# A change to a kernel

A Trainium2 kernel in Tile for eight cores. Each change is traced through the code before it is run; then its result is given, and at the end why.

## The inputs

From the reference program:

~~~python
D_MODEL = 1024
BATCH = 1
SEQ = 512
DEPTH = 1
ATTN_HEADS = 8
HEAD_DIM = 64
ATTN_WIDTH = ATTN_HEADS * HEAD_DIM
MOBA_BLOCK = 256
MOBA_TOPK = 3
MOBA_QCHUNK = 128
REL_BUCKETS = 32
REL_MAX_DISTANCE = 2048
GMLP_WIDTH = D_MODEL // 2
GMLP_GROUPS = 8
GMLP_GROUP_DIM = GMLP_WIDTH // GMLP_GROUPS
GMLP_CHUNK = 128
PEER_HEADS = 8
PEER_NKEYS = 128
PEER_EXPERTS = PEER_NKEYS * PEER_NKEYS
PEER_QDIM = 128
PEER_HALF = PEER_QDIM // 2
PEER_TOPK = 16
PEER_TOKCHUNK = 128
IN_WIDTH = 3 * ATTN_WIDTH + 2 * GMLP_WIDTH + 2 * D_MODEL
NORM_EPS = 1e-6
NEG_INF = -1e30
kernel_name = "hybrid_moba_gmlp_peer_block"
_drawn_inputs = setup_float32
def setup_float32(seed: int = 0) -> dict:
    key = jax.random.key(0)
    ks = jax.random.split(key, 24)
    f32 = jnp.float32
    L = DEPTH
    def nrm(k, shape, scale):
        return jax.random.normal(k, shape, f32) * scale
    return {
        "x": nrm(ks[0], (BATCH, SEQ, D_MODEL), 1.0),
        "c": nrm(ks[1], (BATCH, D_MODEL), 1.0),
        "ada_w": nrm(ks[2], (L, D_MODEL, 6 * D_MODEL), 0.5 * D_MODEL ** -0.5),
        "ada_b": nrm(ks[3], (L, 6 * D_MODEL), 0.02),
        "pre_g1": 1.0 + nrm(ks[4], (L, D_MODEL), 0.02),
        "post_g1": 1.0 + nrm(ks[5], (L, D_MODEL), 0.02),
        "w_in": nrm(ks[6], (L, D_MODEL, IN_WIDTH), D_MODEL ** -0.5),
        "gmlp_ln_g": 1.0 + nrm(ks[7], (L, GMLP_WIDTH), 0.02),
        "gmlp_ln_b": nrm(ks[8], (L, GMLP_WIDTH), 0.02),
        "gmlp_w_s": nrm(ks[9], (L, GMLP_GROUPS, GMLP_CHUNK, GMLP_CHUNK), GMLP_CHUNK ** -0.5),
        "gmlp_b_s": 1.0 + nrm(ks[10], (L, GMLP_GROUPS, GMLP_CHUNK), 0.02),
        "rel_bias": nrm(ks[11], (REL_BUCKETS, ATTN_HEADS), 0.5),
        "w_branch_attn": nrm(ks[12], (L, ATTN_WIDTH, D_MODEL), ATTN_WIDTH ** -0.5),
        "w_branch_gmlp": nrm(ks[13], (L, GMLP_WIDTH, D_MODEL), GMLP_WIDTH ** -0.5),
        "w_out": nrm(ks[14], (L, D_MODEL, D_MODEL), D_MODEL ** -0.5),
        "pre_g2": 1.0 + nrm(ks[15], (L, D_MODEL), 0.02),
        "post_g2": 1.0 + nrm(ks[16], (L, D_MODEL), 0.02),
        "peer_w_query": nrm(ks[17], (L, D_MODEL, PEER_HEADS * PEER_QDIM), D_MODEL ** -0.5),
        "peer_sub_keys": nrm(ks[18], (L, 2, PEER_NKEYS, PEER_HALF), PEER_HALF ** -0.5),
        "peer_u": nrm(ks[19], (L, PEER_EXPERTS, D_MODEL), D_MODEL ** -0.5),
        "peer_v": nrm(ks[20], (L, PEER_EXPERTS, D_MODEL), D_MODEL ** -0.5),
    }
def setup_float32(seed=0):
    import zlib
    import numpy as np
    out = dict(_drawn_inputs(seed))
    spreads = {}
    factors = {'gmlp_ln_g': 3.466, 'gmlp_ln_b': 3.648, 'gmlp_b_s': 2.87, 'post_g2': 8.0}
    for name, (base, spread) in spreads.items():
        noise = np.random.default_rng([zlib.crc32(name.encode()), seed]).standard_normal(out[name].shape)
        drawn = base * np.exp(spread * noise) if base else spread * noise
        out[name] = jnp.asarray(drawn.astype(out[name].dtype))
    for name, factor in factors.items():
        out[name] = (out[name] * factor).astype(out[name].dtype)
    return out
def setup_inputs():
    return {k: jnp.asarray(v).astype(jnp.bfloat16) for k, v in setup_float32(0).items()}
~~~

## The kernel

This version passes the check below. Parts that the changes do not touch are left out, as marked.

~~~python
import numpy as np
import ml_dtypes
from concourse import mybir
import concourse.bass as bass
BF = mybir.dt.bfloat16
F16 = mybir.dt.float16
F32 = mybir.dt.float32
I32 = mybir.dt.int32
AF = mybir.ActivationFunctionType
OP = mybir.AluOpType
AX = mybir.AxisListType
E8 = ("core_a", "core_b", "hbm")
GRP = [list(range(8))]
EPS = 1e-6
BREAKS = list(range(17)) + [22, 30, 40, 54, 73, 99, 134, 182, 246, 332, 450]
CANDS = ((0, 1, 16), (1, 1, 8), (2, 2, 5), (4, 4, 3), (8, 8, 1))
def input_shard_spec():
    return {
        "x": (None, E8, None),
        "c": (None, E8),
        "ada_w": (None, E8, None),
        "rel_bias": (None, E8),
        "gmlp_ln_g": (None, E8),
        "gmlp_ln_b": (None, E8),
        "gmlp_w_s": (None, E8, None, None),
        "gmlp_b_s": (None, E8, None),
        "peer_u": (None, E8, None),
        "peer_v": (None, E8, None),
    }
def _consts():
    bf = ml_dtypes.bfloat16
    ident = np.eye(128)
    flip = np.eye(128)[::-1]
    triu = np.triu(np.ones((128, 128)))
    stk = np.concatenate([np.eye(64), np.eye(64)], 0)
    iota = np.tile(np.arange(128)[None], (128, 1))
    oneh = np.zeros((128, 640))
    for n in range(640):
        rel = 511 - n
        if rel < 0:
            oneh[32, n] = -1e30
        else:
            b = max(i for i, s in enumerate(BREAKS) if s <= rel)
            oneh[b, n] = 1.0
    c1 = np.ascontiguousarray(ident).astype(bf)
    c2 = np.concatenate([flip, triu, stk, iota, oneh], 1).astype(bf)
    kidx = np.tile(np.arange(128)[None], (128, 1))
    code = np.tile(np.arange(54)[None], (128, 1))
    ci = np.concatenate([kidx, code], 1).astype(np.int32)
    blk = np.kron(np.eye(16), np.ones((8, 8))).astype(np.float32)
    return c1, c2, ci, blk
def kernel(tc, ins, outs):
    nc = tc.nc
    V, A, P, T, S = nc.vector, nc.scalar, nc.gpsimd, nc.tensor, nc.sync
    c1, c2, ci, cb = _consts()
    d1 = nc.inline_tensor(c1, "cst1")
    d2 = nc.inline_tensor(c2, "cst2")
    d3 = nc.inline_tensor(ci, "cst3")
    d4 = nc.inline_tensor(cb, "cst4")
    with tc.sbuf_pool(name="sb", bufs=1) as sb, tc.psum_pool(name="ps", bufs=8) as ps, \
            tc.sbuf_pool(name="t4", bufs=3) as p4, tc.sbuf_pool(name="t8", bufs=2) as p8, \
            tc.sbuf_pool(name="u8", bufs=4) as pu:
        ET = mybir.EngineType
        with tc.manual_schedule():
            _n = [0]
            def bank(dt=F32):
                _n[0] += 1
                return ps.tile([128, 512 if dt == F32 else 1024], dt, tag="bk", name=f"bk{_n[0]}")
            def tl(shape, dt, name, tag=None):
                if tag:
                    return sb.tile(shape, dt, name=name, tag=tag)
                return sb.tile(shape, dt, name=name)
            def t4(name, dt=F32, shape=(128, 1024)):
                return p4.tile(list(shape), dt, name=name, tag="t4")
            def exch(dst, src, name, gates=(), **kw):
                with tc.collective(replica_groups=GRP, shared_outs=[dst], sems=1, stream=name) as cc:
                    cc.remote_dma_broadcast_einops(dst, src, remote_sem=cc.sems[0], **kw)
                    for gd, gsrc in gates:
                        P.tensor_copy(gd, gsrc)
                    cc.wait_inc(cc.sems[0], 16, acquire=[dst])
            HEADX = dict(rearrange="R (p a) S f -> S (R p) a f", sizes={"a": 4, "p": 16})
            A2A = dict(rearrange="R p S f -> S p R f")
            AG = dict(repeat="R p f -> S p R f")
            AGT = dict(repeat="R p a t -> S p a (R t)")
            cT = tl([128, 1], BF, "cT")
            ident = tl([128, 128], BF, "ident")
            va = tl([56, 128], BF, "va")
            vb = tl([24, 128], BF, "vb")
            def rows(n):
                return ins[n].rearrange("o (a p) -> (o a) p", p=128)
            ada1 = t4("ada1", BF, (128, 2048))
            xo = tl([64, 1024], BF, "xo", "xo")
            A.dma_start(out=cT[:], in_=ins["c"].rearrange("o p -> p o"))
            for hf in range(2):
                S.dma_start(out=ada1[:, 1024 * hf:1024 * hf + 1024], in_=ins["ada_w"][0][:, 1024 * hf:1024 * hf + 1024])
            S.dma_start(out=xo[:], in_=ins["x"][0])
            S.dma_start(out=ident[:], in_=d1[:, :])
            A.preload_act_table_set("exp_and_others")
            S.dma_start(out=va[8:56, :], in_=rows("ada_b"))
# ... lines 100 to 102 left out
            wi = tl([128, 8, 576], BF, "wi", "wi")
            w_in = ins["w_in"][0]
            cst = tl([128, 1088], BF, "cst")
            S.dma_start(out=cst[:], in_=d2[:, :])
            ws = tl([128, 128], BF, "ws")
            bs = tl([1, 128], BF, "bs")
            S.dma_start(out=bs[:], in_=ins["gmlp_b_s"][0, 0:1, :])
            pid = nc.sync.partition_id()
            def ldwi(c0, o0, n):
                S.dma_start(out=wi[:, :, o0:o0 + n], in_=w_in[:, bass.ds(pid * n + c0, n)].rearrange("(a p) n -> p a n", p=128))
            for s in (2, 4, 0, 1):
                ldwi(512 * s, 64 * s, 64)
            lb = tl([1, 64], BF, "lb")
            S.dma_start(out=lb[:], in_=ins["gmlp_ln_b"][0:1, :])
            lgb = tl([128, 64], BF, "lgb")
            skd = tl([128, 2, 64], BF, "skd")
            ksti = tl([128, 182], I32, "ksti")
            blk = tl([128, 128], F32, "blk")
            kidx, code = ksti[:, 0:128], ksti[:, 128:182]
            flip, triu, stk = cst[:, 0:128], cst[:, 128:256], cst[:, 256:320]
            iota, oneh = cst[:, 320:448], cst[0:33, 448:1088]
            ones = tl([128, 128], BF, "ones")
            V.memset(ones[:], 1.0)
            epsc = tl([128, 1], F32, "epsc")
            V.memset(epsc[:], EPS)
            nhalf = tl([128, 8], F32, "nhalf")
            V.memset(nhalf[:], -0.5)
            qbd = tl([128, 8, 2, 128], F16, "qbd")
            P.memset(qbd[:], 0.0)
            bd = tl([128, 3, 128], BF, "bd")
            P.memset(bd[:], 0.0)
            def bc8(x):
                return x.unsqueeze(2).to_broadcast([128, 8, 64])
            def v3(x):
                return x.rearrange("p (a t) -> p a t", a=8)
            def sumsq(sq):
                pr_ = bank()
                for kt in range(8):
                    T.matmul(pr_[:, 0:64], ones[:], sq[:, kt, :], start=kt == 0, stop=kt == 7)
                return pr_[:, 0:64]
            def rsq(ms, name):
                ln = tl([128, 64], F32, name + "ln", "lnt")
                A.activation(ln[:], ms, AF.Ln, bias=epsc[:, 0:1], scale=1.0 / 1024)
                r = tl([128, 64], F32, name + "r")
                A.activation(r[:], ln[:], AF.Exp, scale=-0.5)
                return r[:].unsqueeze(1).to_broadcast([128, 8, 64])
            def modmm(w, cts):
                pm = bank()
                for k, ct in enumerate(cts):
                    T.matmul(pm[:, 2 * k:2 * k + 2], w[:, 128 * ct:128 * ct + 128], chl[:], start=True, stop=True)
                return pm
            def modout(pm, nct, name):
                mo = tl([128, nct], F32, name + "o")
                V.tensor_reduce(mo[:], pm[:, 0:2 * nct].rearrange("p (c t) -> p c t", t=2), AX.X, OP.add)
                return mo, None if name == "mdb" else tl([128, 8, nct], F32, name + "g")
            def modin(mod, mg, vsl):
                V.tensor_reduce(mod, mg[:].rearrange("p r c -> p c r"), AX.X, OP.add)
                V.tensor_tensor(mod, mod, vsl, OP.add)
            th = tl([128, 1], F32, "th")
            A.activation(th[:], cT[:], AF.Tanh, scale=0.5)
            A.preload_act_table_set("natural_log_exp_and_others")
            A.dma_start(out=rb[0:32, :], in_=ins["rel_bias"][:, :])
            A.dma_start(out=ws[:], in_=ins["gmlp_w_s"][0, 0])
            cnd = tl([128, 1], F32, "cnd")
            V.scalar_tensor_tensor(cnd[:], th[:], 1.0, cT[:], OP.add, OP.mult)
            chl = tl([128, 2], F16, "chl")
            V.tensor_scalar(chl[:, 0:1], cnd[:], 0.5, None, OP.mult)
# ... lines 170 to 177 left out
            hT = p8.tile([128, 8, 512], F16, name="hT", tag="t8")
# ... lines 179 to 196 left out
            def warm(n):
                pwm = bank()
                for _ in range(n):
                    T.matmul(pwm[:], ones[:], cst[:, 0:512], start=True, stop=True)
# ... lines 201 to 213 left out
            scr = nc.dram_tensor("lscr", [1, 640], BF)
# ... lines 215 to 241 left out
            ada2 = p8.tile([128, 4096], BF, name="ada2", tag="t8")
            us = [pu.tile([128, 4, 1024], BF, name=f"u{i}", tag="u8") for i in range(4)]
            def ldwb(i):
                S.dma_start(out=wb[i][:], in_=ins[("w_branch_attn", "w_branch_gmlp")[i]][0].rearrange("(q a) n -> q a n", a=4))
            def ldw(w, n, i0, i1):
                S.dma_start(out=w[:, i0:i1], in_=ins[n][0, 128 * i0:128 * i1, :].rearrange("(a p) n -> p a n", p=128))
            def ldwq(i):
                S.dma_start(out=wq[i][:], in_=ins["peer_w_query"][0, 512 * i:512 * i + 512, :].rearrange("(a p) n -> p a n", p=128))
            def ldu(i):
                if i == 0:
                    S.dma_start(out=us[i][:], in_=ins["peer_u"][0, 512 * i:512 * i + 512, :].rearrange("(a p) d -> p a d", p=128))
                    return
                for b in range(4):
                    S.dma_start(out=us[i][32 * b:32 * b + 32].rearrange("e a (g c) -> e (a g) c", g=4),
                                in_=ins["peer_u"][0, 512 * i:512 * i + 512, 256 * b:256 * b + 256].rearrange("(g e) c -> e g c", e=32))
            def lduh(i, h):
                S.dma_start(out=us[i][:, 2 * h:2 * h + 2],
                            in_=ins["peer_u"][0, 512 * i:512 * i + 512, :].rearrange("(a p) d -> p a d", p=128)[:, 2 * h:2 * h + 2])
            def ldwbh(i, h):
                S.dma_start(out=wb[i][:, 2 * h:2 * h + 2],
                            in_=ins[("w_branch_attn", "w_branch_gmlp")[i]][0].rearrange("(q a) n -> q a n", a=4)[:, 2 * h:2 * h + 2])
# ... lines 263 to 266 left out
            for hf in range(2):
                ycc.wait_inc(ycc.sems[7 + hf], 16, acquire=[hT[:, 4 * hf:4 * hf + 4]])
            S.dma_start(out=eb[:], in_=bass.AP(tensor=scr[0:1, :].tensor, offset=0, ap=[[1, 128], [1, 512]]))
            ldwi(512 * 3, 64 * 3, 64)
# ... lines 271 to 303 left out
            P.tensor_copy(wb[0][0:1, 0, 0:1], st[0:1, 0, 0:1])
            ycc.wait_inc(ycc.sems[6], 16, acquire=[stg[:]])
            ldwb(0)
            def ldada(c0, c1):
                S.dma_start(out=ada2[:, c0:c1], in_=ins["ada_w"][0][:, 2048 + c0:2048 + c1])
            ldada(0, 3072)
# ... lines 310 to 323 left out
            def zumm(k0, k1):
                for kt in range(k0, k1):
                    T.matmul(pzu[0:64, :], wi[:, kt, 192:256], hT[:, kt, :], start=kt == 0, stop=kt == 7)
# ... lines 327 to 331 left out
            def scores(i):
                n = 128 * (i + 1)
                pS = pSs[i] = bank()
                T.matmul(pS[:, 0:n], flip, eb[:, 384 - 128 * i:512], start=True, stop=False)
                T.matmul(pS[:, 0:n], qT[:, 128 * i:128 * i + 128], kT[:, 0:n], start=False, stop=True)
            gts = t4("gts", F32, (128, 8, 2, 64))
            pgs = [None, None]
            def gmm(s, k0, k1):
                if k0 == 0:
                    pgs[s] = bank()
                for kt in range(k0, k1):
                    T.matmul(pgs[s][:], wi[:, kt, 320 + 128 * s:448 + 128 * s], hT[:, kt, :], start=kt == 0, stop=kt == 7)
            def gact(s):
                A.activation(gts[:, :, s, :], pgs[s][:].rearrange("p (r t) -> p r t", r=8), AF.Tanh, scale=0.5)
            def smax(i):
                n = 128 * (i + 1)
                V.tensor_reduce(nm[:, i:i + 1], pSs[i][:, 0:n], AX.X, OP.max, negate=True)
                pe = pes[i] = tl([128, 512], F16, f"pe{i}", f"pe{i}")
                A.activation(pe[:, 0:n], pSs[i][:, 0:n], AF.Exp, bias=nm[:, i:i + 1], accum_out=zz[:, i:i + 1])
            ptps, ptss = {}, {}
            def pscale(i):
                n = 128 * (i + 1)
                V.reciprocal(rz[:, i:i + 1], zz[:, i:i + 1])
                V.tensor_scalar(pes[i][:, 0:n], pes[i][:, 0:n], rz[:, i:i + 1], None, OP.mult)
            def ptr(i):
                pt = ptps[i] = bank(F16)
                for j in range(i + 1):
                    T.transpose(pt[:, 128 * j:128 * j + 128], pes[i][:, 128 * j:128 * j + 128], ident16[:])
            def ptev(i):
                n = 128 * (i + 1)
                pts = ptss[i] = tl([128, 512], F16, f"pts{i}", f"pts{i % 2}")
                V.tensor_copy(pts[:, 0:n], ptps[i][:, 0:n])
            def pvm(i):
                for j in range(i + 1):
                    T.matmul(pya[0:64, 128 * i:128 * i + 128], vsb[:, j, :], ptss[i][:, 128 * j:128 * j + 128],
                             start=j == 0, stop=j == i)
# ... lines 368 to 375 left out
            rv = tl([128, 4], F32, "rv")
            vn = tl([128, 4, 64], F16, "vn")
            smax(3)
            smax(2)
            V.tensor_reduce(sm[:], stg[:].rearrange("p r f -> p f r"), AX.X, OP.add)
            smax(1)
            V.tensor_scalar(mu[:], sm[:, 0:4], 1.0 / 512, None, OP.mult)
            smax(0)
            V.tensor_tensor(mu2[:], mu[:], mu[:], OP.mult)
            pscale(3)
            V.scalar_tensor_tensor(var[:], sm[:, 4:8], 1.0 / 512, mu2[:], OP.mult, OP.subtract)
            pscale(2)
            V.tensor_scalar(var[:], var[:], EPS, None, OP.add)
            P.tensor_tensor(gz2[:], gz[:], mu[:].unsqueeze(2).to_broadcast([128, 4, 64]), OP.subtract)
            P.tensor_tensor(gz2[:], gz2[:], lgb[:].unsqueeze(1).to_broadcast([128, 4, 64]), OP.mult)
            P.tensor_tensor(rv[:], var[:], nhalf[:, 0:4], OP.pow)
            P.tensor_tensor(vn[:], gz2[:], rv[:].unsqueeze(2).to_broadcast([128, 4, 64]), OP.mult)
            A.preload_act_table_set("gelu_apprx_tanh_and_others")
            gu = tl([64, 512], F32, "gu", "gu")
            A.activation(gu[:], pzu[0:64, :], AF.Gelu_apprx_tanh)
            ptr(3)
            pscale(1)
            ptr(2)
            pscale(0)
            gmm(0, 2, 4)
            ptr(1)
            ptr(0)
            pya = bank()
            ptev(3)
            pvm(3)
# ... lines 406 to 411 left out
            for i in range(4):
                T.matmul(pmx[0:64, 128 * i:128 * i + 128], vn[:, i, :], wsT[:], start=False, stop=i == 3)
            gmm(0, 4, 8)
            yas = tl([64, 8, 2, 64], F16, "yas", "hl")
            pya3 = pya[0:64, :].rearrange("p (r t) -> p r t", r=8)
            yg = tl([64, 512], F32, "yg", "f21")
            ygs = tl([64, 8, 2, 64], F16, "ygs", "ygs")
            yg3 = yg[:].rearrange("p (r t) -> p r t", r=8)
            A.copy(yas[:, :, 0, :], pya3)
            V.tensor_tensor(yas[:, :, 1, :], pya3, yas[:, :, 0, :], OP.subtract)
            V.tensor_tensor(yg[:], pmx[0:64, :], gu[:], OP.mult)
            A.copy(ygs[:, :, 0, :], yg3)
            gact(0)
            V.tensor_tensor(ygs[:, :, 1, :], yg3, ygs[:, :, 0, :], OP.subtract)
            gmm(1, 0, 8)
            gact(1)
            pvb = bank(BF)
            T.transpose(pvb[:, 0:24], vb[:], ident[0:24, 0:24])
            vt2 = tl([128, 24], F32, "vt2")
            V.tensor_copy(vt2[:], pvb[:, 0:24])
            pm2 = modmm(ada2, range(24))
            mo2, _ = modout(pm2, 24, "mdb")
            yex = [(ydst[0], yas[:].rearrange("p r s t -> p r (s t)"), HEADX), (ydst[1], ygs[:].rearrange("p r s t -> p r (s t)"), HEADX),
                   *[(ydst[2 + s], gts[:, :, s, :], A2A) for s in range(2)], (mg2[:], mo2[:], AG)]
            for k, (d_, s_, kw) in enumerate(yex):
                if k == 1:
                    P.tensor_copy(wo[0:1, 3, 0:1], yas[0:1, 0, 1, 0:1])
                    ldw(wo, "w_out", 3, 5)
                ycc.remote_dma_broadcast_einops(d_, s_, remote_sem=ycc.sems[k], **kw)
            P.tensor_copy(wo[0:1, 5, 0:1], mo2[0:1, 0:1])
            for k, (d_, _, _) in enumerate(yex):
                ycc.wait_inc(ycc.sems[k], 16, acquire=[d_])
            ldw(wo, "w_out", 5, 8)
            ldu(0)
# ... lines 446 to 450 left out
            us_ = [tl([128, 8, 64], F32, f"mu_{bi}", f"f2{bi}") for bi in range(2)]
            def branch(bi, yr, hf):
                pA = pAs[bi, hf] = bank()
                for ct in range(4):
                    for a in range(4):
                        for hl in range(2):
                            T.matmul(pA[:, 64 * ct:64 * ct + 64], wb[bi][:, a, 512 * hf + 128 * ct:512 * hf + 128 * ct + 128],
                                     yr[:, a, hl, :], start=a == 0 and hl == 0, stop=a == 3 and hl == 1)
            def bmul(bi, hf):
                h4 = slice(4 * hf, 4 * hf + 4)
                V.scalar_tensor_tensor(us_[bi][:, h4], gtr[:, 8 * bi + 4 * hf:8 * bi + 4 * hf + 4, :], 1.0,
                                       pAs[bi, hf][:, 0:256].rearrange("p (a t) -> p a t", a=4), OP.add, OP.mult)
            def zbank(n):
                b_ = bank()
                T.matmul(b_[:, 0:n], bd[:, 0, :], cst[:, 0:n], start=True, stop=False)
                return b_
# ... lines 467 to 472 left out
            def madd(hf):
                V.tensor_tensor(us_[0][:, hs[hf]], us_[0][:, hs[hf]], us_[1][:, hs[hf]], OP.add)
                A.activation(mh[:, hs[hf], 0, :], us_[0][:, hs[hf]], AF.Copy, scale=0.5)
            def mlo(hf):
                V.scalar_tensor_tensor(mh[:, hs[hf], 1, :], us_[0][:, hs[hf]], 0.5, mh[:, hs[hf], 0, :], OP.mult, OP.subtract)
# ... lines 478 to 499 left out
            a2 = tl([128, 8], F32, "a2")
            V.scalar_tensor_tensor(a2[:], mod2[:, 16:24], 1.0, vt2[:, 8:16], OP.add, OP.mult)
            xa = tl([128, 8, 64], F32, "xa", "gu")
            P.tensor_tensor(xa[:], xT[:], bc8(a2[:]), OP.mult)
            uts = {}
            def utrans(ch, a0=0, a1=4, dve=()):
                if a0 == 0:
                    uts[ch] = tl([128, 8, 4, 128], BF, f"ut{ch}", f"t{'CB'[ch // 2]}{ch % 2}")
                for a in range(a0, a1):
                    pu_ = bank(BF)
                    for kt in range(8):
                        T.transpose(pu_[:, 128 * kt:128 * kt + 128], us[ch][:, a, 128 * kt:128 * kt + 128], ident[:])
                    (V.tensor_copy if a in dve else A.copy)(uts[ch][:, :, a, :], pu_[:].rearrange("p (k e) -> p k e", k=8))
            def vtrans(ch):
                ut = uts[ch] = tl([128, 4, 4, 128, 2], BF, f"ut{ch}", f"t{'CB'[ch // 2]}{ch % 2}")
                utf = ut[:].rearrange("p f a e s -> p f a (e s)").bitcast(F32)
                uf = us[ch][:].bitcast(F32)
                for a in range(4):
                    V.transpose(utf[:, :, a, :].rearrange("p f (g i) -> p g f i", g=4),
                                uf[:, a, :].rearrange("p (g j f) -> p g f j", g=4, f=4))
            w_ = tl([128, 8, 64], F32, "w_", "f20")
            sq1 = tl([128, 8, 64], BF, "sq1", "nsq")
            xw = tl([128, 8, 64], BF, "xw", "pe0")
            wsq = tl([128, 8, 64], BF, "wsq", "pe1")
            wa = tl([128, 8, 64], F32, "wa", "f21")
            for pi_, (d0_, d1_) in enumerate(pieces):
                h4 = slice(d0_, d1_)
                py_ = pYs[pi_][:, 0:64 * (d1_ - d0_)].rearrange("p (a t) -> p a t", t=64)
                V.tensor_tensor(w_[:, h4], py_, bc8(cf1[:])[:, h4], OP.mult)
                A.activation(sq1[:, h4], py_, AF.Square)
                A.activation(wsq[:, h4], w_[:, h4], AF.Square)
                (V if pi_ else P).tensor_tensor(xw[:, h4], w_[:, h4], xT[:, h4], OP.mult)
            V.tensor_tensor(wa[:], w_[:], bc8(a2[:]), OP.mult)
            ms1 = sumsq(sq1)
            ln1 = tl([128, 64], F32, "ln1")
            A.activation(ln1[:], ms1, AF.Ln, bias=epsc[:, 0:1], scale=1.0 / 1024)
            r1t = tl([128, 64], F32, "r1t")
            A.activation(r1t[:], ln1[:], AF.Exp, scale=-0.5)
            sww = sumsq(wsq)
            sxw = sumsq(xw)
            r1 = r1t[:].unsqueeze(1).to_broadcast([128, 8, 64])
            t_ = tl([128, 64], F32, "t_")
            V.tensor_tensor(t_[:], sww, r1t[:], OP.mult)
            V.scalar_tensor_tensor(t_[:], sxw, 2.0, t_[:], OP.mult, OP.add)
            V.tensor_tensor(t_[:], t_[:], r1t[:], OP.mult)
            V.tensor_tensor(t_[:], t_[:], sx[:], OP.add)
            r2 = rsq(t_[:], "n2")
            P.tensor_tensor(wa[:], wa[:], r1, OP.mult)
            V.tensor_tensor(wa[:], wa[:], xa[:], OP.add)
            h2 = tl([128, 8, 64], F32, "h2", "ygs")
            h2h = tl([128, 8, 64], F16, "h2h", "qT")
            for h4 in hs[::-1]:
                V.tensor_tensor(h2[:, h4], wa[:, h4], r2[:, h4], OP.mult)
            for kt in (5, 6, 7):
                A.activation(h2h[:, kt, :], h2[:, kt, :], AF.Identity, bias=sh2[:, kt:kt + 1])
            V.tensor_tensor(h2h[:, 0:5], h2[:, 0:5], bc8(sh2)[:, 0:5], OP.add)
            ycc.remote_dma_broadcast_einops(h2g[:], h2h[:], remote_sem=ycc.sems[5], **AGT)
            P.tensor_copy(us[1][0:1, 0, 0:1], h2h[0:1, 0, 0:1])
            ycc.wait_inc(ycc.sems[5], 16, acquire=[h2g[:]])
            ycm.__exit__(None, None, None)
            ldu(1)
            S.dma_start(out=ksti[:], in_=d3[:, :])
            xl = tl([128, 4, 128], BF, "xl", "rwh")
            S.dma_start(out=xl[:], in_=ins["x"][0].rearrange("(c i) (g f) -> (i g) c f", c=4, g=8))
            S.dma_start(out=blk[:], in_=d4[:, :])
            h2p = tl([128, 8, 512], F16, "h2p", "wi")
            for a in range(8):
                S.dma_start(out=h2p[16 * a:16 * a + 16].rearrange("p k t -> p (k t)"), in_=h2g[:, a, :])
            ldada(3072, 4096)
            ldu(2)
            ldu(3)
            h2l = tl([128, 8, 64], F16, "h2l", "kT")
            for h4 in hs:
                V.tensor_tensor(h2[:, h4], h2[:, h4], bc8(sh2)[:, h4], OP.add)
                V.tensor_tensor(h2l[:, h4], h2[:, h4], h2h[:, h4], OP.subtract)
            wr = tl([128, 64, 8], F16, "wr", "lrow")
            V.tensor_tensor(wr[:].rearrange("p t a -> p a t"), w_[:], r1, OP.mult)
            pq = zbank(512)
            utrans(0)
            for hl, k4 in ((0, 0), (1, 0), (0, 1), (1, 1)):
                for j in range(8):
                    for kt in range(4 * k4, 4 * k4 + 4):
                        T.matmul(pq[:, 64 * j:64 * j + 64], wq[kt // 4][:, kt % 4, 128 * j:128 * j + 128], (h2h, h2l)[hl][:, kt, :],
                                 start=False, stop=hl == 1 and j == 7 and kt == 7)
            psk = bank(BF)
            skT = tl([128, 128], BF, "skT")
            T.transpose(psk[:, 0:128], skd[:].rearrange("p s d -> p (s d)"), ident[:])
            V.tensor_copy(skT[:], psk[:, 0:128])
            pxl = bank()
            for ch in range(4):
                T.matmul(pxl[:, 128 * ch:128 * ch + 128], wr[:, 16 * ch:16 * ch + 16, :].rearrange("p t a -> p (t a)"), ident16[:],
                         start=True, stop=True)
            pq3 = v3(pq[:])
            for g in range(2):
                r = slice(64 * g, 64 * g + 64)
                A.copy(qbd[r, :, 0, r], pq3[r])
                V.tensor_tensor(qbd[r, :, 1, r], pq3[r], qbd[r, :, 0, r], OP.subtract)
            A.preload_act_table_set("gelu_apprx_tanh_and_others")
            Ab = tl([128, 16, 4, 8, 16], BF, "Ab", "tA")
            H = Ab
            def uphase(a):
                pa = bank()
                for kt in range(8):
                    T.matmul(pa[:], uts[0][:, kt, a, :] if a < 4 else uts[a // 4][:, kt // 2, a % 4, :, kt % 2], (h2g if a < 4 else h2p)[:, kt, :], start=kt == 0, stop=kt == 7)
                A.activation(Ab[:, a].rearrange("p c r i -> p r c i"), pa[:].rearrange("p (r c i) -> p r c i", r=8, c=4),
                             AF.Gelu_apprx_tanh)
            uphase(0)
            wrl = tl([128, 4, 128], F32, "wrl", "f21")
            A.copy(wrl[:], pxl[:].rearrange("p (c f) -> p c f", c=4))
            x1 = tl([128, 4, 128], F32, "x1", "f20")
            P.tensor_tensor(x1[:], wrl[:], xl[:], OP.add)
            vtrans(1)
            uphase(1)
            sct = t4("sct", F32, (128, 8, 128))
            for half in range(2):
                psc = bank()
                for jj in range(4):
                    j = 4 * half + jj
                    for hl in range(2):
                        T.matmul(psc[:, 128 * jj:128 * jj + 128], qbd[:, j, hl, :], skT[:], start=hl == 0, stop=hl == 1)
                V.scalar_tensor_tensor(sct[:, 4 * half:4 * half + 4, :].bitcast(I32),
                                       psc[:].bitcast(I32).rearrange("p (j k) -> p j k", j=4), -128,
                                       kidx.unsqueeze(1).to_broadcast([128, 4, 128]), OP.bitwise_and, OP.bitwise_or)
            for a in (2, 3):
                uphase(a)
# ... lines 625 to 637 left out
            ti = tl([128, 4, 2, 16], I32, "ti")
            V.tensor_scalar(ti[:], tv[:].bitcast(I32), 127, None, OP.bitwise_and)
            ti1 = tl([128, 4, 16], I32, "ti1")
            V.tensor_scalar(ti1[:], ti[:, :, 0, :], 7, None, OP.logical_shift_left)
            cand = tl([128, 4, 54], F32, "cand")
            ee = tl([128, 4, 54], I32, "ee")
            off = 0
            for r1s, cnt, r2n in CANDS:
                o = slice(off, off + cnt * r2n)
                off += cnt * r2n
                sh = [128, 4, cnt, r2n]
                V.tensor_tensor(cand[:, :, o].rearrange("p h (a b) -> p h a b", a=cnt),
                                tv[:, :, 0, r1s:r1s + cnt].unsqueeze(3).to_broadcast(sh),
                                tv[:, :, 1, 0:r2n].unsqueeze(2).to_broadcast(sh), OP.add)
                V.tensor_tensor(ee[:, :, o].rearrange("p h (a b) -> p h a b", a=cnt),
                                ti1[:, :, r1s:r1s + cnt].unsqueeze(3).to_broadcast(sh),
                                ti[:, :, 1, 0:r2n].unsqueeze(2).to_broadcast(sh), OP.bitwise_or)
            V.scalar_tensor_tensor(cand[:].bitcast(I32), cand[:].bitcast(I32), -64,
                                   code.unsqueeze(1).to_broadcast([128, 4, 54]), OP.bitwise_and, OP.bitwise_or)
            sel = tl([128, 4, 16], F32, "sel")
            wk = tl([128, 4, 54], F32, "wk")
# ... lines 659 to 695 left out
            for g in range(2):
                r = slice(64 * g, 64 * g + 64)
                V.tensor_copy(bd[r, 0:2, r], e1[r])
                V.tensor_tensor(bd[r, 2, r].rearrange("p (h k) -> p h k", h=4), gw[r],
                                gs[r].unsqueeze(2).to_broadcast([64, 4, 16]), OP.mult)
            pp = bank()
            for m in range(3):
                T.matmul(pp[:, 64 * m:64 * m + 64], bd[:, m, :], stk, start=True, stop=True)
            pairs = tl([128, 3, 64], BF, "pairs")
            V.tensor_copy(pairs[:].rearrange("p m t -> p (m t)"), pp[:, 0:192])
            Gr = [tl([128, 8, 16, 16], BF, f"Gr{ch}", f"Gr{ch}") for ch in range(4)]
            vs = []
            def ldv(i):
                v = pu.tile([128, 4, 1024], BF, name=f"v{i}", tag="u8")
                vs.append(v)
                S.dma_start(out=v[:], in_=ins["peer_v"][0, 512 * i:512 * i + 512, :].rearrange("(a p) d -> p a d", p=128))
            for i in range(4):
                ldv(i)
            ohs = {}
            def onehot(ch):
                oh = ohs[ch] = p8.tile([128, 2, 128, 16], BF, name=f"oh{ch}", tag="t8")
                def pbc(m):
                    return pairs[:, m, 16 * ch:16 * ch + 16].unsqueeze(1).to_broadcast([128, 128, 16])
                V.tensor_tensor(oh[:, 1], rep[:], pbc(1), OP.is_equal)
                V.tensor_tensor(oh[:, 0], rep[:], pbc(0), OP.is_equal)
                V.tensor_tensor(oh[:, 0], oh[:, 0], pbc(2), OP.mult)
            def gates(ch):
                oh = ohs[ch]
                Gs = t4(f"Gs{ch}", BF, (128, 8, 16, 16))
                for q4 in range(4):
                    pG = bank()
                    for tt in range(4):
                        tq = 4 * q4 + tt
                        T.matmul(pG[:, 128 * tt:128 * tt + 128], oh[:, 1, :, tq], oh[:, 0, :, tq], start=True, stop=True)
                    A.copy(Gs[:, :, :, 4 * q4:4 * q4 + 4].rearrange("p r a t -> p (r a) t"),
                           pG[:].rearrange("p (t c) -> p c t", t=4))
                exch(Gr[ch][:].rearrange("p r a t -> p r (a t)"), Gs[:].rearrange("p r a t -> p r (a t)"), f"g{ch}", **A2A)
            def hmul(ch, a4):
                aa = slice(4 * a4, 4 * a4 + 4)
                V.tensor_tensor(H[:, aa, ch], Ab[:, aa, ch], Gr[ch][:, :, aa, :].rearrange("p r a t -> p a r t"), OP.mult)
            onehot(0)
            uphase(12)
            uphase(13)
            gates(0)
            onehot(1)
            modin(mod2[:, 24:32], mg3, vt[:, 48:56])
            cf2 = tl([128, 8], F32, "cf2")
            V.tensor_tensor(cf2[:], mod2[:, 24:32], vt2[:, 16:24], OP.mult)
            c2r = tl([128, 16, 8], F16, "c2r")
            V.tensor_copy(c2r[:], cf2[:].unsqueeze(1).to_broadcast([128, 16, 8]))
            for a in (14, 15):
                uphase(a)
            gates(1)
            pc2 = bank()
            T.matmul(pc2[:, 0:128], c2r[:].rearrange("p t a -> p (t a)"), ident16[:], start=True, stop=True)
            cf2b = tl([128, 128], F32, "cf2b")
            A.copy(cf2b[:], pc2[:, 0:128])
            for a4 in range(4):
                hmul(0, a4)
            onehot(2)
            for a4 in range(4):
                hmul(1, a4)
            A.preload_act_table_set("natural_log_exp_and_others")
            yp = tl([128, 4, 1024], BF, "yp", "wi")
            os_ = tl([128, 4, 128], BF, "os", "xo")
            of = p8.tile([128, 4, 8, 128], BF, name="of", tag="t8")
            ss = tl([128, 4], F32, "ss")
            fin = {}
            def vmm(ch, pv, cols, a):
                T.matmul(pv, H[:, a, ch].rearrange("p r i -> p (r i)"), vs[a // 4][:, a % 4, cols], start=a == 0, stop=a == 15)
            def vsend(ch):
                yr = tl([128, 8, 128], BF, f"yr{ch}", f"Gr{ch}")
                exch(yr[:], yp[:, ch], f"y{ch}", rearrange="R (S i) (g f) -> S (i g) R f", sizes={"i": 16, "g": 8})
                return yr
            def post1(ch, yr):
                if ch < 3:
                    y = tl([128, 128], F32, f"yy{ch}", f"pe{ch % 2}")
                    V.tensor_reduce(y[:], yr[:].rearrange("p r f -> p f r"), AX.X, OP.add)
                    y = y[:]
                else:
                    y = bank()[:, 0:128]
                    for r in range(8):
                        T.matmul(y, ident[:], yr[:, r, :], start=r == 0, stop=r == 7)
                sq = tl([128, 128], BF, f"sqf{ch}", "nsq")
                A.activation(sq[:], y, AF.Square, accum_out=ss[:, ch:ch + 1])
                t = tl([128, 128], F32, f"tf{ch}", f"pe{2 + ch % 2}")
                V.tensor_tensor(t[:], y, cf2b[:], OP.mult)
                fin[ch] = t
            def post2(ch):
                pss = bank()
                T.matmul(pss[:, 0:1], blk[:], ss[:, ch:ch + 1], start=True, stop=True)
                ln = tl([128, 1], F32, f"lnf{ch}")
                A.activation(ln[:], pss[:, 0:1], AF.Ln, bias=epsc[:, 0:1], scale=1.0 / 1024)
                r3 = tl([128, 1], F32, f"r3{ch}")
                A.activation(r3[:], ln[:], AF.Exp, scale=-0.5)
                V.scalar_tensor_tensor(os_[:, ch], fin[ch][:], r3[:], x1[:, ch], OP.mult, OP.add)
                if ch == 3:
                    ol = tl([16, 8, 1024], BF, "ol", "tA")
                    exch(ol[:], os_[:, ch], "o3", repeat="R (i g) f -> S i R (g f)", sizes={"i": 16, "g": 8})
                    S.dma_start(out=outs[0][0].rearrange("(r c i) d -> c i r d", r=8, c=4)[ch], in_=ol[:])
                    return
                exch(of[:, ch], os_[:, ch], f"o{ch}", **AG)
                S.dma_start(out=outs[0][0].rearrange("(r c i) (g f) -> c (i g) r f", r=8, c=4, g=8)[ch], in_=of[:, ch])
            yr = None
            for ch in range(3):
                pv = [bank(), bank()]
                for a in range(16):
                    if a == 12 and ch < 2:
                        gates(ch + 2)
                    if a == 12 and ch:
                        post2(ch - 1)
                    for hf in range(2):
                        vmm(ch, pv[hf][:], slice(512 * hf, 512 * hf + 512), a)
                A.copy(yp[:, ch, 0:512], pv[0][:])
                V.tensor_copy(yp[:, ch, 512:1024], pv[1][:])
                yr = vsend(ch)
                if ch == 0:
                    onehot(3)
                post1(ch, yr)
                if ch < 2:
                    for a4 in range(4):
                        hmul(ch + 2, a4)
            pv = bank()
            for a in range(16):
                vmm(3, pv[:], slice(0, 512), a)
            post2(2)
            A.copy(yp[:, 3, 0:512], pv[:])
            for q in (2, 3):
                pv = bank()
                for a in range(16):
                    vmm(3, pv[:, 0:256], slice(256 * q, 256 * q + 256), a)
                (V.tensor_copy if q == 2 else A.copy)(yp[:, 3, 256 * q:256 * q + 256], pv[:, 0:256])
            yr = vsend(3)
            post1(3, yr)
            post2(3)
~~~

## The check

Each version is built for the chip and then run in the instruction-level simulator with its race detector on. The run must end, and the outputs must be finite and agree with the reference within bounds. A version can fail by a data race, a semaphore race, a deadlock, NaN or inf, wrong values, a read of memory that it has not written, or a refusal by the build. The simulator fills memory that was never written with NaN and refuses most reads of bytes that still belong to an earlier tile. Tile gives a tile its slot at its first write; tiles of one tag take their slots in the order in which the code first writes them, while other ready work may be reordered; a deadlock over slots is found when the kernel is built. The race detector takes semaphore waits and drains, with what follows from them, as order. Queue order serves between TensorE's matmuls and transposes, except in the row-tile case below; on another engine it does not order a compute instruction's write after an earlier compute instruction's read, whatever the distance. It also counts as data races, when nothing orders them, two engines on one PSUM bank and 32-partition quadrant, reads included; two matmuls from different row tiles of one tiling mode into one bank and quadrant; and two Pool instructions in which different Q7 cores both read or both write the same 16 partitions, the cores being counted from each operand's start partition. A wait on an engine's compute instruction covers its earlier compute instructions. Most reads of SBUF or PSUM bytes last written under another tensor's name are refused, padding included.

## Change 1, to the kernel above

~~~diff
--- before.py
+++ after.py
@@ -48,7 +48,8 @@
     code = np.tile(np.arange(54)[None], (128, 1))
     ci = np.concatenate([kidx, code], 1).astype(np.int32)
     blk = np.kron(np.eye(16), np.ones((8, 8))).astype(np.float32)
-    return c1, c2, ci, blk
+    blk2 = np.kron(np.ones((8, 8)), np.eye(16)).astype(np.float32)
+    return c1, c2, ci, np.concatenate([blk, blk2], 1)
 def kernel(tc, ins, outs):
     nc = tc.nc
     V, A, P, T, S = nc.vector, nc.scalar, nc.gpsimd, nc.tensor, nc.sync
@@ -117,7 +118,7 @@
             lgb = tl([128, 64], BF, "lgb")
             skd = tl([128, 2, 64], BF, "skd")
             ksti = tl([128, 182], I32, "ksti")
-            blk = tl([128, 128], F32, "blk")
+            blk = tl([128, 2, 128], F32, "blk")
             kidx, code = ksti[:, 0:128], ksti[:, 128:182]
             flip, triu, stk = cst[:, 0:128], cst[:, 128:256], cst[:, 256:320]
             iota, oneh = cst[:, 320:448], cst[0:33, 448:1088]
@@ -390,6 +391,9 @@
             P.tensor_tensor(gz2[:], gz2[:], lgb[:].unsqueeze(1).to_broadcast([128, 4, 64]), OP.mult)
             P.tensor_tensor(rv[:], var[:], nhalf[:, 0:4], OP.pow)
             P.tensor_tensor(vn[:], gz2[:], rv[:].unsqueeze(2).to_broadcast([128, 4, 64]), OP.mult)
+            xb = tl([128, 512], BF, "xb", "rwh")
+            P.tensor_copy(xb[:, 0:384].rearrange("p (t a) -> p a t", a=8), xT[:, :, 0:48])
+            P.tensor_copy(xb[:, 384:512].rearrange("p (a t) -> p a t", a=8), xT[:, :, 48:64])
             A.preload_act_table_set("gelu_apprx_tanh_and_others")
             gu = tl([64, 512], F32, "gu", "gu")
             A.activation(gu[:], pzu[0:64, :], AF.Gelu_apprx_tanh)
@@ -544,11 +548,13 @@
             V.tensor_tensor(t_[:], t_[:], r1t[:], OP.mult)
             V.tensor_tensor(t_[:], t_[:], sx[:], OP.add)
             r2 = rsq(t_[:], "n2")
-            P.tensor_tensor(wa[:], wa[:], r1, OP.mult)
-            V.tensor_tensor(wa[:], wa[:], xa[:], OP.add)
+            for h4 in hs:
+                P.tensor_tensor(wa[:, h4], wa[:, h4], r1[:, h4], OP.mult)
+            for h4 in hs:
+                V.tensor_tensor(wa[:, h4], wa[:, h4], xa[:, h4], OP.add)
             h2 = tl([128, 8, 64], F32, "h2", "ygs")
             h2h = tl([128, 8, 64], F16, "h2h", "qT")
-            for h4 in hs[::-1]:
+            for h4 in hs:
                 V.tensor_tensor(h2[:, h4], wa[:, h4], r2[:, h4], OP.mult)
             for kt in (5, 6, 7):
                 A.activation(h2h[:, kt, :], h2[:, kt, :], AF.Identity, bias=sh2[:, kt:kt + 1])
@@ -559,9 +565,7 @@
             ycm.__exit__(None, None, None)
             ldu(1)
             S.dma_start(out=ksti[:], in_=d3[:, :])
-            xl = tl([128, 4, 128], BF, "xl", "rwh")
-            S.dma_start(out=xl[:], in_=ins["x"][0].rearrange("(c i) (g f) -> (i g) c f", c=4, g=8))
-            S.dma_start(out=blk[:], in_=d4[:, :])
+            S.dma_start(out=blk[:].rearrange("p s m -> p (s m)"), in_=d4[:, :])
             h2p = tl([128, 8, 512], F16, "h2p", "wi")
             for a in range(8):
                 S.dma_start(out=h2p[16 * a:16 * a + 16].rearrange("p k t -> p (k t)"), in_=h2g[:, a, :])
@@ -572,8 +576,9 @@
             for h4 in hs:
                 V.tensor_tensor(h2[:, h4], h2[:, h4], bc8(sh2)[:, h4], OP.add)
                 V.tensor_tensor(h2l[:, h4], h2[:, h4], h2h[:, h4], OP.subtract)
-            wr = tl([128, 64, 8], F16, "wr", "lrow")
-            V.tensor_tensor(wr[:].rearrange("p t a -> p a t"), w_[:], r1, OP.mult)
+            wr = tl([128, 512], F16, "wr", "lrow")
+            V.tensor_tensor(wr[:, 0:384].rearrange("p (t a) -> p a t", a=8), w_[:, :, 0:48], r1[:, :, 0:48], OP.mult)
+            V.tensor_tensor(wr[:, 384:512].rearrange("p (a t) -> p a t", a=8), w_[:, :, 48:64], r1[:, :, 48:64], OP.mult)
             pq = zbank(512)
             utrans(0)
             for hl, k4 in ((0, 0), (1, 0), (0, 1), (1, 1)):
@@ -587,8 +592,9 @@
             V.tensor_copy(skT[:], psk[:, 0:128])
             pxl = bank()
             for ch in range(4):
-                T.matmul(pxl[:, 128 * ch:128 * ch + 128], wr[:, 16 * ch:16 * ch + 16, :].rearrange("p t a -> p (t a)"), ident16[:],
-                         start=True, stop=True)
+                cc_ = slice(128 * ch, 128 * ch + 128)
+                T.matmul(pxl[:, cc_], wr[:, cc_], ident16[:], start=True, stop=False)
+                T.matmul(pxl[:, cc_], xb[:, cc_], ident[:], start=False, stop=True)
             pq3 = v3(pq[:])
             for g in range(2):
                 r = slice(64 * g, 64 * g + 64)
@@ -604,10 +610,8 @@
                 A.activation(Ab[:, a].rearrange("p c r i -> p r c i"), pa[:].rearrange("p (r c i) -> p r c i", r=8, c=4),
                              AF.Gelu_apprx_tanh)
             uphase(0)
-            wrl = tl([128, 4, 128], F32, "wrl", "f21")
-            A.copy(wrl[:], pxl[:].rearrange("p (c f) -> p c f", c=4))
             x1 = tl([128, 4, 128], F32, "x1", "f20")
-            P.tensor_tensor(x1[:], wrl[:], xl[:], OP.add)
+            A.copy(x1[:], pxl[:].rearrange("p (c f) -> p c f", c=4))
             vtrans(1)
             uphase(1)
             sct = t4("sct", F32, (128, 8, 128))
@@ -741,15 +745,17 @@
             modin(mod2[:, 24:32], mg3, vt[:, 48:56])
             cf2 = tl([128, 8], F32, "cf2")
             V.tensor_tensor(cf2[:], mod2[:, 24:32], vt2[:, 16:24], OP.mult)
-            c2r = tl([128, 16, 8], F16, "c2r")
-            V.tensor_copy(c2r[:], cf2[:].unsqueeze(1).to_broadcast([128, 16, 8]))
+            c2r = tl([128, 2, 128], F16, "c2r")
+            V.tensor_copy(c2r[:, 0].rearrange("p (t a) -> p t a", a=8), cf2[:].unsqueeze(1).to_broadcast([128, 16, 8]))
+            V.tensor_copy(c2r[:, 1].rearrange("p (a t) -> p a t", a=8), cf2[:].unsqueeze(2).to_broadcast([128, 8, 16]))
             for a in (14, 15):
                 uphase(a)
             gates(1)
             pc2 = bank()
-            T.matmul(pc2[:, 0:128], c2r[:].rearrange("p t a -> p (t a)"), ident16[:], start=True, stop=True)
-            cf2b = tl([128, 128], F32, "cf2b")
-            A.copy(cf2b[:], pc2[:, 0:128])
+            for s in range(2):
+                T.matmul(pc2[:, 128 * s:128 * s + 128], c2r[:, s], ident16[:], start=True, stop=True)
+            cf2b = tl([128, 2, 128], F32, "cf2b")
+            A.copy(cf2b[:].rearrange("p s f -> p (s f)"), pc2[:, 0:256])
             for a4 in range(4):
                 hmul(0, a4)
             onehot(2)
@@ -773,17 +779,15 @@
                     V.tensor_reduce(y[:], yr[:].rearrange("p r f -> p f r"), AX.X, OP.add)
                     y = y[:]
                 else:
-                    y = bank()[:, 0:128]
-                    for r in range(8):
-                        T.matmul(y, ident[:], yr[:, r, :], start=r == 0, stop=r == 7)
+                    y = pyr[:, 0:128]
                 sq = tl([128, 128], BF, f"sqf{ch}", "nsq")
                 A.activation(sq[:], y, AF.Square, accum_out=ss[:, ch:ch + 1])
                 t = tl([128, 128], F32, f"tf{ch}", f"pe{2 + ch % 2}")
-                V.tensor_tensor(t[:], y, cf2b[:], OP.mult)
+                V.tensor_tensor(t[:], y, cf2b[:, ch // 3], OP.mult)
                 fin[ch] = t
             def post2(ch):
                 pss = bank()
-                T.matmul(pss[:, 0:1], blk[:], ss[:, ch:ch + 1], start=True, stop=True)
+                T.matmul(pss[:, 0:1], blk[:, ch // 3], ss[:, ch:ch + 1], start=True, stop=True)
                 ln = tl([128, 1], F32, f"lnf{ch}")
                 A.activation(ln[:], pss[:, 0:1], AF.Ln, bias=epsc[:, 0:1], scale=1.0 / 1024)
                 r3 = tl([128, 1], F32, f"r3{ch}")
@@ -791,10 +795,15 @@
                 V.scalar_tensor_tensor(os_[:, ch], fin[ch][:], r3[:], x1[:, ch], OP.mult, OP.add)
                 if ch == 3:
                     ol = tl([16, 8, 1024], BF, "ol", "tA")
-                    exch(ol[:], os_[:, ch], "o3", repeat="R (i g) f -> S i R (g f)", sizes={"i": 16, "g": 8})
+                    exch(ol[:], os_[:, ch], "o3", repeat="R (g i) f -> S i R (g f)", sizes={"i": 16, "g": 8})
                     S.dma_start(out=outs[0][0].rearrange("(r c i) d -> c i r d", r=8, c=4)[ch], in_=ol[:])
                     return
+                if ch == 2:
+                    zcc.remote_dma_broadcast_einops(of[:, ch], os_[:, ch], remote_sem=zcc.sems[3], **AG)
+                    return
                 exch(of[:, ch], os_[:, ch], f"o{ch}", **AG)
+                ostore(ch)
+            def ostore(ch):
                 S.dma_start(out=outs[0][0].rearrange("(r c i) (g f) -> c (i g) r f", r=8, c=4, g=8)[ch], in_=of[:, ch])
             yr = None
             for ch in range(3):
@@ -815,16 +824,30 @@
                 if ch < 2:
                     for a4 in range(4):
                         hmul(ch + 2, a4)
-            pv = bank()
-            for a in range(16):
-                vmm(3, pv[:], slice(0, 512), a)
-            post2(2)
-            A.copy(yp[:, 3, 0:512], pv[:])
-            for q in (2, 3):
-                pv = bank()
+            yr = tl([128, 8, 128], BF, "yr3", "Gr3")
+            zcm = tc.collective(replica_groups=GRP, shared_outs=[yr[:], of[:, 2]], sems=4, stream="z")
+            zcc = zcm.__enter__()
+            zp = ((0, 4), (4, 6), (6, 8))
+            pyr = None
+            for k, (g0, g1) in enumerate(zp):
+                cols = slice(128 * g0, 128 * g1)
+                pv = bank()[:, 0:128 * (g1 - g0)]
                 for a in range(16):
-                    vmm(3, pv[:, 0:256], slice(256 * q, 256 * q + 256), a)
-                (V.tensor_copy if q == 2 else A.copy)(yp[:, 3, 256 * q:256 * q + 256], pv[:, 0:256])
-            yr = vsend(3)
+                    vmm(3, pv, cols, a)
+                (V.tensor_copy if k == 1 else A.copy)(yp[:, 3, cols], pv)
+                zcc.remote_dma_broadcast_einops(yr[16 * g0:16 * g1], yp[:, 3, cols], remote_sem=zcc.sems[k],
+                                                rearrange="R (S i) (g f) -> S (g i) R f", sizes={"i": 16, "f": 128})
+                if k == 0:
+                    post2(2)
+            zcc.wait_inc(zcc.sems[3], 16, acquire=[of[:, 2]])
+            for k, (g0, g1) in enumerate(zp):
+                zcc.wait_inc(zcc.sems[k], 16, acquire=[yr[16 * g0:16 * g1]])
+            zcm.__exit__(None, None, None)
+            ostore(2)
+            pyr = bank()
+            for k, (g0, g1) in enumerate(zp):
+                for r in range(8):
+                    T.matmul(pyr[:, 0:128], ident[16 * g0:16 * g1, :], yr[16 * g0:16 * g1, r, :], start=k == 0 and r == 0,
+                             stop=k == 2 and r == 7)
             post1(3, yr)
             post2(3)
~~~

### Trace

1. Hunks in order.
 - `_consts`: `blk2` is added, so `d4` becomes [128, 256].
 - `blk` grows to [128, 2, 128] F32.
 - `xb`, tag `rwh`: two Pool copies of `xT`.
 - `wa` is multiplied and added in halves; the `h2` order is reversed.
 - The `xl` load goes; the `blk` load becomes 256 wide.
 - `wr` becomes flat [128, 512], with its last 128 columns in (a t) order.
 - `pxl`: two matmuls per 128 columns.
 - `x1` is copied from `pxl`; `wrl` and its Pool add go.
 - `c2r` and `cf2b` get two layouts.
 - `post1`/`post2` index by `ch // 3`; chunk 3 reads `pyr`.
 - `o3` becomes `(g i)`; `o2` goes out through `zcc`, with `ostore` split off.
 - The tail has one collective with 4 semaphores, `yr3` in three partition bands, and 24 matmuls into `pyr`.

2. Is `blk2` right for the new order? `np.kron(np.ones((8, 8)), np.eye(16))` joins rows p and q when p%16 == q%16. With p = 16g + i, that sums over g for a fixed i, which is the token sum needed for chunk 3. `ch // 3` is 0, 0, 0, 1. `d4` holds `blk` in columns 0:128 and `blk2` in 128:256, and the load flattens `(s m)` the same way. This agrees.

3. Who writes `xb`, and is each operand legal? The first copy fills columns 0:384, as 48 tokens by 8. The second fills 384:512, as 8 by 16. Together they cover all 512 columns. Both are SBUF to SBUF on 128 partitions from partition 0, so each Q7 core keeps to its own 16 partitions. The writer of `xT` and the earlier user of tag `rwh` lie in omitted lines; nothing printed contradicts the earlier slot use. The size, 1024 bytes per partition, equals that of the old `xl`.

4. `wr` and `pxl`. For ch=0 the columns 0:128 are (t a), t 0..15; for ch=2 they are 256:384; for ch=3 they are (a t), t 48..63. `xb` has the same split. The first matmul is F16 by F16 with `start=True`, the second BF by BF with `start=False`. Does the `start=True` of ch=1 spoil ch=0? It clears the bank's bits but not its data, and the ch=0 group has already received both terms, so its values stay. Both contract over K=128, one row tile, in queue order. The sum now holds the residual plus the scaled branch, which `wrl` plus `xl` held before. `x` is drawn as bf16, so the cast costs nothing if `xT` is its transpose.

5. `x1`, tag `f20`, succeeds `w_`. The last reads of `w_` are the two `wr` writes on Vector, traced before `A.copy(x1[:], ...)`, so Tile can release the slot. `A.copy` reads PSUM and writes F32 SBUF, which is legal. `xl` has no reader left.

6. `wa` in halves: Pool multiplies half 0, then half 1; Vector adds to each; `h2` multiplies in the same order. All dependencies are through named tiles that Tile tracks. `r1` and `r2` are [128, 8, 64] broadcasts, so slicing dim 1 is valid. `h2h` for kt 5..7 comes from Scalar and 0..4 from Vector, as before. No hazard is found here.

7. `c2r`: `[:, 0]` is (t a) and `[:, 1]` is (a t), both fully written. `pc2` gets two completed one-matmul groups at columns 0:128 and 128:256; the second start leaves the first's data intact. `cf2b` flattens to 256 columns, and `cf2b[:, ch // 3]` has shape [128, 128].

8. The exchanges in the tail. For k=0 the columns are 0:512, g=4, so (g i) is 64 partitions and the destination is `yr[0:64]`. For k=1 the columns are 512:768, 32 partitions, `yr[64:96]`. For k=2 the columns are 768:1024, `yr[96:128]`. Semaphores 0, 1 and 2 serve one send each and semaphore 3 serves `of[:, 2]`, each waited with 16. Could one wait be met by another's increments? No: each index has one send and one wait. `post2(2)` runs after k=0, with `fin[2]` and `ss` already set by `post1(2)`. `ostore(2)` follows the wait that acquires `of[:, 2]`. `yr3` takes tag `Gr3`, whose last reader is `hmul(3, ...)`, traced in the ch=1 trip. There is no cycle in the printed lines.

9. `o3`: `R (g i) f -> S i R (g f)` matches chunk 3's partition order. `x1[:, 3]`, `fin[3]` and `r3` are all (g i). Values agree.

10. The last matmuls:
 `T.matmul(pyr[:, 0:128], ident[16 * g0:16 * g1, :], yr[16 * g0:16 * g1, r, :], start=k == 0 and r == 0, ...)`.
 - Trips k=0, r=0..7: rows 0:64, K=64, row tile at 0 of the 64-row mode.
 - Trips k=1, r=0..7: rows 64:96, K=32, row tile at 64 of the 32-row mode.
 - Trips k=2, r=0..7: rows 96:128, K=32, row tile at 96 of the 32-row mode.
 
 Values first: `ident[64:96, :]` has its ones at columns 64..95, so each band fills its output rows and adds zero elsewhere; the sum is right if executed in order. The start partitions 0, 64 and 96 are legal tile positions, as the Trainium skill's TensorE matmul page lists 0/32/64/96 for the row.

11. Does anything order k=1, r=7 against k=2, r=0? Both write `pyr[:, 0:128]`, one bank, all four quadrants, from row tiles 64 and 96 of one 32-row mode. The page on PSUM states that different row tiles may not access one bank at the same time and that software must synchronise them; it reports error 1004 for wide outputs such as this one's 128 columns. Tile gives same-engine TensorE pairs queue order only, and the check says queue order does not serve across row tiles. Between the two calls the code has no wait: all `zcc.wait_inc` calls precede the first of the 24 matmuls, and no other engine's work stands between k=1 and k=2. The old code used `ident[:]` with K=128, one row tile. The pair is unordered.

12. The k=0 to k=1 step changes mode from 64 to 32 rows, so by the "one tiling mode" clause it is not the flagged pair. The k=1/k=2 pair does not depend on the schedule.

13. Weighing: layouts, semaphores and slots close on the printed lines; hidden lines leave the `rwh` history and total space open. The firm finding is step 11, met at the tail on every schedule: the forecast is a PSUM data race between the row tiles at 64 and 96 writing `pyr`. A build refusal of these operands is less likely, since their positions are legal.

Verdict before the run: it fails with a data race (chance of passing: 6 in 100).

### Result

The version failed with a data race.

~~~text
concourse.bass_interp.WorkerRaceCondition: Worker process crashed during simulation: 1 (exit code 1), 2 (exit code 1), 3 (exit code 1), 4 (exit code 1), 8 (exit code 1)
Worker 1 raised bass_rust.PsumBankConflict: PSUM bank conflict (core 0): PE WRITE(bk93_1876) and the earlier PE WRITE(bk93_1876) both use PSUM bank 5, partitions 0-31, and nothing orders them: the earlier instruction is PE instruction #2009 and engine PE is only synchronized with PE instructions through #1977. PSUM collision: two Tensor Engine matmuls from different row tiles (stationary operands at SBUF partitions 64 and 96, tiling mode 32x128) write the same PSUM bank quadrant (partitions 0-127 and 0-127) without ordering. The PE array runs different row tiles of one tiling mode concurrently [cut]
Prior Instruction I-1892 :  PE Matmult out=[dt.float32@bk93_1876_set:[[512, 128], [1, 128]]] in=[dt.bfloat16@yr3_1802_set+66432:[[1024, 32], [1, 128]], dt.bfloat16@ident_112_set+8192:[[128, 32], [1, 128]]] start_tensor_calc=False stop_tensor_calc=False tile_size=(32, 128) tile_position=(64, 0) ldweights=False  layer=timed_kernel
Current Instruction I-1893 :  PE Matmult wait:S[DMAHOSTGEN0_88]>=160 out=[dt.float32@bk93_1876_set:[[512, 128], [1, 128]]] in=[dt.bfloat16@yr3_1802_set+98304:[[1024, 32], [1, 128]], dt.bfloat16@ident_112_set+12288:[[128, 32], [1, 128]]] start_tensor_calc=False stop_tensor_calc=False tile_size=(32, 128) tile_position=(96, 0) ldweights=False  layer=timed_kernel
Prior Instruction Traceback:
File "kernel.py", line 850, in kernel
T.matmul(pyr[:, 0:128], ident[16 * g0:16 * g1, :], yr[16 * g0:16 * g1, r, :], start=k == 0 and r == 0,
~~~

## Trying a fix

Step 11 found it: I-1892 (k=1, r=7, row tile 64) and I-1893 (k=2, r=0, row tile 96) both write `bk93_1876`, which is `pyr`, in 32x128 mode. Limiting each band's output to its own quadrants separates the row tiles and keeps the banded reduction.

~~~diff
--- before.py
+++ after.py
@@ -848,6 +848,6 @@
             for k, (g0, g1) in enumerate(zp):
                 for r in range(8):
-                    T.matmul(pyr[:, 0:128], ident[16 * g0:16 * g1, :], yr[16 * g0:16 * g1, r, :], start=k == 0 and r == 0,
-                             stop=k == 2 and r == 7)
+                    T.matmul(pyr[16 * g0:16 * g1, 0:128], ident[16 * g0:16 * g1, 16 * g0:16 * g1], yr[16 * g0:16 * g1, r, :],
+                             start=r == 0, stop=r == 7)
             post1(3, yr)
             post2(3)
~~~

The bands now write partitions 0:64, 64:96 and 96:128, so no two row tiles share a bank and quadrant. Each diagonal identity block copies its band, and each band's `start` clears only its own quadrants, so eight terms sum there. No space is added. The risks are the smaller tiles at positions 64 and 96 in rows and columns, and a later fault in the `o3` path that the crash hid; both look small. Chance of passing: 86 in 100.

The patched version passed the check.

The pass confirms the cause and that nothing else in the change stops the check; the patched version was not run on a chip. The patch cures the fault: different row tiles still run on queue order alone, but they no longer meet in one quadrant. It gives up nothing of the change, keeps the 24 matmuls and adds no wait. The printed code shows no other reduction over partition bands to mend.

## Why change 1 failed

The deciding rule is in the check's text and the Trainium skill's PSUM page: TensorE queue order does not separate different row tiles of one tiling mode that write one bank and quadrant. Before the change each matmul contracted all 128 rows with `ident[:]`, in one row tile, so queue order sufficed.

A run on the chip can fail too: the page measured error 1004 for such writes at four or more fp32 columns, and here there are 128. A late third band could keep the two apart in a given run (not run).

The trace in hindsight. The forecast was right. Step 11 decided it, on the row starts 64 and 96 worked out in step 10. Step 11's "Between the two calls the code has no wait" holds for the source lines but not for the built program: I-1893 carries `wait:S[DMAHOSTGEN0_88]>=160`. The finding stands, since that wait does not cover I-1892.

The result agrees with step 12: the message names the 64/96 pair, although the step from k=0 to k=1 comes earlier in the queue. The patched version's pass settles for the simulator the layouts, and also the `rwh` history and the space, which step 13 left open on omitted lines.

To carry over. When an accumulation over partitions is split into bands, work out each operand's start partition and row count: bands of one tiling mode at different row positions that write one PSUM bank and quadrant need an ordering beyond the TensorE queue, and a wait on incoming data need not give it. Where each band fills only its own output rows, writing only those quadrants removes the need.
